# A change to a kernel

A Trainium2 kernel in Tile. Each change is traced through the code before it is run; then its result is given, and at the end why.

## The inputs

From the reference program:

~~~python
D_MODEL = 1024
BATCH = 1
SEQ = 512
DEPTH = 2
GRID_W = 64
CTX_LEN = 256
N_HEADS = 8
QK_NOPE = 64
QK_ROPE = 32
V_DIM = 64
Q_LORA = 256
KV_LORA = 128
ROPE_BASE = 10000.0
Q_BLOCK = 128
SGU_DIM = 256
SGU_HEADS = 4
CHUNK = 128
POOL_DIM = 256
POOL_WINDOWS = (2, 4, 8, 16)
N_POOL = len(POOL_WINDOWS)
POOL_GDIM = POOL_DIM // N_POOL
FOURIER_DIM = 256
FOURIER_HEADS = 4
ATTN_DIM = N_HEADS * V_DIM
MIX_DIM = ATTN_DIM + SGU_DIM + POOL_DIM + FOURIER_DIM
OFF_Q = 0
OFF_KV = OFF_Q + Q_LORA
OFF_KR = OFF_KV + KV_LORA
OFF_SGU = OFF_KR + QK_ROPE
OFF_POOL = OFF_SGU + 2 * SGU_DIM
OFF_FOURIER = OFF_POOL + POOL_DIM
IN_DIM = OFF_FOURIER + FOURIER_DIM
D_FF = ((8 * D_MODEL + 3 * 256 - 1) // (3 * 256)) * 256
LN_EPS = 1e-6
DEEPNORM_ALPHA = (2.0 * DEPTH) ** 0.25
DEEPNORM_BETA = (8.0 * DEPTH) ** -0.25
kernel_name = 'hybrid_parallel_mixer_dit'
~~~

The reference program's inputs, by name, type and shape:

~~~text
x: float32 [1, 512, 1024]
c: float32 [1, 1024]
ctx: float32 [1, 256, 1024]
c_ctx: float32 [1024]
w_mod: float32 [2, 1024, 6144]
b_mod: float32 [2, 6144]
w_in: float32 [2, 1024, 1440]
q_norm: float32 [2, 256]
w_uq: float32 [2, 256, 768]
kv_norm: float32 [2, 128]
w_uk: float32 [2, 128, 512]
w_uv: float32 [2, 128, 512]
sgu_ln_g: float32 [2, 256]
sgu_ln_b: float32 [2, 256]
w_spatial: float32 [2, 4, 128, 128]
b_spatial: float32 [2, 4, 128]
w_pool: float32 [2, 4, 64, 64]
pool_scale: float32 [2, 256]
w_fourier: float32 [2, 256, 256]
w_out: float32 [2, 1280, 1024]
ln1_g: float32 [2, 1024]
ln1_b: float32 [2, 1024]
w_ffn1: float32 [2, 1024, 2816]
w_ffn3: float32 [2, 1024, 2816]
w_ffn2: float32 [2, 2816, 1024]
ln2_g: float32 [2, 1024]
ln2_b: float32 [2, 1024]
~~~

## The kernel

This version passes the check below. Parts that the changes do not touch are left out, as marked.

~~~python
import math
from contextlib import ExitStack
import numpy as np
import concourse.bass as bass
import concourse.tile as tile
from concourse import mybir
from concourse.masks import make_identity
from concourse._compat import with_exitstack
F32 = mybir.dt.float32
F32R = mybir.dt.float32r
AF = mybir.ActivationFunctionType
ALU = mybir.AluOpType
AX = mybir.AxisListType.X
MARK = lambda label: None
P = 128
D = 1024
KD = D // P
LX, LC = 512, 256
NTX, NTC = LX // P, LC // P
NT = NTX + NTC
LJ = LX + LC
NH = 8
DFF = 2816
NF = DFF // P
ALPHA = 4.0 ** 0.25
EPS = 1e-6
QSCALE = 96.0 ** -0.5
# ... lines 28 to 33 stand in the diff
PC, PX, PL = 8, 280, 800
FX, FC = LX // 2 + 2, LC // 2 + 2
def host_tables():
    f8 = np.float64
    t = np.arange(LX)
    inv = (10000.0 ** (-np.arange(8, dtype=np.float32) / 8)).astype(np.float32)
    row = (t // 64).astype(np.float32)[:, None] * inv
    col = (t % 64).astype(np.float32)[:, None] * inv
# ... lines 42 to 44 left out
    rq = np.ones((P, LX))
    rq[64:96] = cos.T
    rq[96:128] = sin.T
    rk = np.stack([cos, sin], 0).reshape(2, NTX, P, 32).transpose(2, 0, 1, 3)
    d = np.arange(64)
    a64 = 2 * np.pi * ((d[:, None] * d[None]) % 64) / 64
    cb, sb = np.zeros((P, P)), np.zeros((P, P))
    for h in range(2):
        cb[h * 64:h * 64 + 64, h * 64:h * 64 + 64] = np.cos(a64)
        sb[h * 64:h * 64 + 64, h * 64:h * 64 + 64] = -np.sin(a64)
    def dft(L):
        n = L // 2 + 2
        tt = np.arange(L)[:, None]
        k = np.arange(n)[None]
        a = 2 * np.pi * ((tt * k) % L) / L
        c, s = np.cos(a), np.sin(a)
        s[(2 * tt * k) % L == 0] = 0.0
        c[:, L // 2 + 1:] = 0.0
        s[:, L // 2:] = 0.0
# ... lines 64 to 66 left out
    for gi, w in enumerate(POOLW):
# ... lines 68 to 77 left out
    return dict(t_rq=f4(rq), t_rk=f4(rk), t_cb=f4(np.stack([cb, sb], 1)),
                t_fx=f4(dft(LX)), t_fc=f4(dft(LC)), t_cnt=f4(cnt))
@with_exitstack
def hybrid_kernel(ctx: ExitStack, tc: tile.TileContext, out: bass.AP, g: dict):
    nc = tc.nc
    cp = ctx.enter_context(tc.tile_pool(name="cp", bufs=1))
# ... lines 84 to 93 left out
    def nm(s):
        cnt[0] += 1
        return f"{s}_{cnt[0]}"
    def U(dt=F32, n=UW):
        return up.tile([P, UW], dt, tag="U", name=nm("u"))[:, :n]
    def Y(n=512):
        return yp.tile([P, 512], F32, tag="Y", name=nm("y"))[:, :n]
    def ST(n):
        return stp.tile([P, 16], F32, tag="st", name=nm("st"))[:, :n]
    def BC():
        return U(n=D)
    def S4(n=UW):
        return sp.tile([P, UW], F32, tag="S4", name=nm("s4"))[:, :n]
    def W8():
        return wp.tile([P, 2, WW], F32R, tag="W8", name=nm("w8"))
    def PS():
        return ps1.tile([P, 512], F32, tag="S", name=nm("ps"))
    def PD():
        return ps2.tile([P, 2, 512], F32, tag="D", name=nm("pd"))
    scoped = [None]
    kT, ckvT = [], []
    def phase(kind):
        if scoped[0] is not None:
            scoped[0].__exit__(None, None, None)
            scoped[0] = None
        if kind is None:
            return
# ... lines 121 to 127 stand in the diff
        return sc[0].tile([P, UW], dt, tag="I", name=nm("i"))[:, :n]
    def FT():
        return sc[0].tile([P, UW], F32, tag="F", name=nm("f"))[:, :D]
    def E():
        return sc[0].tile([P, LJ], F32, tag="E", name=nm("e"), bufs=6)
    f = lambda ap: ap.bitcast(F32)
    A_ = nc.scalar
    V_ = nc.vector
    G_ = nc.gpsimd
    T_ = nc.tensor
    def split(hi, lo, src, hi_eng="a"):
        if hi_eng == "a":
            A_.copy(out=hi, in_=src)
        else:
            V_.tensor_copy(hi, src)
        V_.tensor_tensor(out=lo, in0=src, in1=f(hi), op=ALU.subtract)
    def mm3(ps, lh, ll, rh, rl, start, stop):
        T_.matmul(ps, lhsT=ll, rhs=rh, start=start, stop=False)
        T_.matmul(ps, lhsT=lh, rhs=rl, start=False, stop=False)
        T_.matmul(ps, lhsT=lh, rhs=rh, start=False, stop=stop)
    def wload(src, shape, scale=None):
        n = int(np.prod(shape))
        st = S4(n)
        w = W8()
        dims = " ".join(f"d{i}" for i in range(len(shape)))
        kw = {f"d{i}": s for i, s in enumerate(shape)}
        v = lambda ap: ap.rearrange(f"p ({dims}) -> p {dims}", **kw) if len(shape) > 1 else ap
        nc.sync.dma_start(out=v(st), in_=src)
        if scale is not None:
            V_.tensor_scalar(out=st, in0=st, scalar1=scale, scalar2=None, op0=ALU.mult)
        split(w[:, 0, :n], w[:, 1, :n], st)
        return v(w[:, 0, :n]), v(w[:, 1, :n])
    ident = cp.tile([P, P], F32, name="ident")
    make_identity(nc, ident)
    mhalf = cp.tile([P, 8], F32, name="mhalf")
    V_.memset(mhalf, -0.5)
    rq = cp.tile([P, LX], F32, name="rq")
    rk = cp.tile([P, 2, NTX, 32], F32, name="rk")
    cb = cp.tile([P, 2, P], F32, name="cb")
    ic = cp.tile([P, 2, 5, 8], F32, name="ic")
    modT = cp.tile([P, 2, 4, 2, KD], F32, name="modT")
    PV = cp.tile([P, 2, 41], F32, name="PV")
    sst = cp.tile([P, KD, 32], F32, name="sst")
# ... lines 171 to 176 stand in the diff
    pc = PS()
    T_.transpose(pc[:, :16], cr[:16], ident[:16, :16])
    V_.memset(sst, 0.0)
    A_.activation(out=sst[:, :, 0:2], in_=pc[:, :16].rearrange("p (s k) -> p k s", s=2), func=AF.Silu)
    def params(l):
        pr = Y(P)
# ... lines 183 to 211 stand in the diff
                    w = S4(2 * n)
                    nc.sync.dma_start(out=w, in_=src[k, :, ty, c0:c0 + 2 * n])
                    ws.append(w)
            for j in range(4):
                T_.matmul(ps[32 * j:32 * j + 32, :n], lhsT=sst[:, k, :], rhs=ws[j // 2][:, (j % 2) * n:(j % 2 + 1) * n],
                          start=(k == 0), stop=(k == KD - 1), tile_position=(0, 32 * j))
            yield
        m = Y(n)
        V_.tensor_tensor(out=m, in0=ps[:, :n], in1=bt, op=ALU.add)
        pt = None
        ni = n // P
# ... lines 223 to 229 stand in the diff
            if pt is None:
                pt = PS()
                for q in range(ni):
                    T_.transpose(pt[:, q * P:(q + 1) * P], m[:, q * P:(q + 1) * P], ident)
            pv_ = pt[:, :n].rearrange("p (i j r) -> p i j r", i=ni, j=4)
            for s in range(2):
                dst = modT[:, l, slot, s, c0 // P:c0 // P + 2 * ni].rearrange("p (j i) -> p i j", i=ni)
                if slot in (1, 3):
                    V_.tensor_scalar(out=dst, in0=pv_[:, :, 2 * i:2 * i + 2, s], scalar1=1.0, scalar2=None, op0=ALU.add)
                else:
                    V_.tensor_copy(dst, pv_[:, :, 2 * i:2 * i + 2, s])
    def run(gen):
        for _ in gen:
            pass
    filler = []
    def fill(n=1):
        while n and filler:
            try:
                next(filler[0])
                n -= 1
            except StopIteration:
                filler.pop(0)
# ... lines 252 to 262 left out
    def add(key, src, shape):
# ... lines 264 to 267 left out
        V_.tensor_tensor(out=ab[:, 0], in0=pg, in1=modT[:, l, slot + 1, s], op=ALU.mult)
        V_.tensor_tensor(out=ab[:, 1], in0=pb, in1=modT[:, l, slot + 1, s], op=ALU.mult)
        V_.tensor_tensor(out=ab[:, 1], in0=ab[:, 1], in1=modT[:, l, slot, s], op=ALU.add)
        return ab[:, 0], ab[:, 1]
    def to_hT(tiles, dst, Acol, Bcol, ks=range(KD)):
        n = len(tiles) * P
        for k in ks:
            ps = PS()
            for i, t in enumerate(tiles):
                T_.transpose(ps[:, i * P:(i + 1) * P], t[:, k * P:(k + 1) * P], ident)
            y = Y(n)
            A_.activation(out=y, in_=ps[:, :n], func=AF.Identity, scale=Acol[:, k:k + 1], bias=Bcol[:, k:k + 1])
            d = dst(k)
            split(d[:, 0], d[:, 1], y)
    def rstd(var, n, scale, out_):
        G_.tensor_scalar(out=out_, in0=var, scalar1=scale, scalar2=EPS, op0=ALU.mult, op1=ALU.add)
        G_.tensor_tensor(out=out_, in0=out_, in1=mhalf[:, :n], op=ALU.pow)
    def ln_stats(src, w):
        st = stp.tile([P, 2, 6], F32, tag="bn", name=nm("bn"))
# ... lines 287 to 289 left out
        mv = ST(3)
        V_.bn_aggr(out=mv[:, 0:2], in_=st[:, :nch].rearrange("p a b -> p (a b)"))
        rstd(mv[:, 1:2], 1, 1.0, mv[:, 2:3])
        return mv
    def gates(l, which, s, src=None):
# ... lines 295 to 297 left out
    def lnbc(name, l, scale=None, src=None):
        t = (src or BC)()
        nc.sync.dma_start(out=t, in_=g[name][l:l + 1, :].to_broadcast([P, D]))
        if scale is not None:
            A_.mul(t, t, scale)
        return t
    class Stream:
        def __init__(self, s, l):
            self.s = s
            self.nt = NTX if s == 0 else NTC
            self.L = self.nt * P
            self.jt = NTC if s == 0 else 0
            self.off = self.jt * P
        def alloc(self, n, src=None):
            r = []
            if self.s == 0:
                for _ in range(n):
                    r.append((src or U)(F32R, 1024).rearrange("p (a b) -> p a b", a=2))
            else:
                for i in range(0, n, 2):
                    t = (src or U)(F32R, 1024).rearrange("p (k a b) -> p k a b", k=2, a=2)
                    r += [t[:, j] for j in range(min(2, n - i))]
            return r
    def inproj(l, groups, make_h):
        at = {}
        ssq = ST(12)
        rs = ST(12)
        if l == 1:
            G_.memset(ssq, 0.0)
        for gi, grp in enumerate(groups):
# ... lines 328 to 334 stand in the diff
                    acc += [PS(), PS()]
            for k in range(KD):
# ... lines 337 to 343 stand in the diff
                    ts_ = slice(t * P, (t + 1) * P)
# ... lines 345 to 357 stand in the diff
            for st, t in grp:
                a = at[(st.s, t)]
                j = st.jt + t
                junk = Y(256)
                if c0 == 0:
                    A_.activation(out=junk, in_=a[:, 0:256], func=AF.Square, accum_out=ssq[:, j:j + 1])
# ... lines 364 to 369 stand in the diff
                G_.tensor_tensor(out=rs[:, i + j0:i + j1], in0=rs[:, i + j0:i + j1], in1=mhalf[:, :j1 - j0], op=ALU.pow)
            for st, t in grp:
                a = at[(st.s, t)]
                j = st.jt + t
                if c0 == 0:
                    V_.tensor_scalar(out=a[:, 0:256], in0=a[:, 0:256], scalar1=rs[:, j:j + 1], scalar2=None,
                                     op0=ALU.mult)
                V_.tensor_scalar(out=a[:, 256:384], in0=a[:, 256:384], scalar1=rs[:, 6 + j:7 + j], scalar2=None,
                                 op0=ALU.mult)
        for tp in range(2):
            krp = [at[(0, 2 * tp)][:, 384:416], at[(0, 2 * tp + 1)][:, 384:416]]
            for i, kr in enumerate(krp):
                tt = 2 * tp + i
                tmp = Y(64)
                v = lambda ap: ap.rearrange("p (h c i) -> p h c i", h=2, c=2)
                sv = v(rk[:, 1, tt])
                tv = v(tmp[:, 0:32])
                kv_ = v(kr)
                G_.tensor_tensor(out=tv[:, :, 0], in0=kv_[:, :, 1], in1=sv[:, :, 0], op=ALU.mult)
# ... lines 389 to 394 stand in the diff
        acc = {(0, 0): d0[:, 0], (0, 1): d0[:, 1], (0, 2): d1[:, 0], (0, 3): d1[:, 1]}
        if len(streams) > 1:
            for t in range(NTC):
                acc[(1, t)] = PS()
        for k in range(KD):
            if k % 2 == 0:
                w = getw(("B", l, k), 1)
            fill()
            for st in streams:
                for t in range(st.nt):
                    h = st.hT[k]
                    ts_ = slice(t * P, (t + 1) * P)
                    mm3(acc[(st.s, t)], h[:, 0, ts_], h[:, 1, ts_], w[0][:, k % 2], w[1][:, k % 2],
                        k == 0, k == KD - 1)
        sgb = Y().rearrange("p (a c) -> p a c", a=2)
        nc.sync.dma_start(out=sgb[:, 0], in_=g["sgu_ln_g"][l:l + 1, :].to_broadcast([P, 256]))
        nc.sync.dma_start(out=sgb[:, 1], in_=g["sgu_ln_b"][l:l + 1, :].to_broadcast([P, 256]))
        for st in streams:
# ... lines 413 to 421 left out
            for t in range(st.nt):
                a = acc[(st.s, t)]
                mv = ln_stats(a[:, 256:512], 256)
# ... lines 425 to 430 left out
    def chunk_c(l, streams):
        ws = [getw(("C", l, 0), 0), getw(("C", l, 4), 0)]
        for st in streams:
# ... lines 434 to 452 left out
    def chunk_d(l, streams):
        ws = [getw(("D", l, 0), 1), getw(("D", l, 4), 2)]
        pts = []
        for m in range(2):
            pt = I(n=PL)
            G_.memset(pt, 0.0)
            pts.append(pt)
            for st in streams:
                fill(2)
                ps = PS()
                ms = slice(m * P, (m + 1) * P)
                for k in range(KD):
                    h = st.hT[k]
                    w = ws[k // 4]
                    mm3(ps[:, :st.L], w[0][:, k % 4, ms], w[1][:, k % 4, ms], h[:, 0], h[:, 1], k == 0, k == KD - 1)
                o = PX if st.s == 0 else PC
                A_.copy(out=pt[:, o:o + st.L], in_=ps[:, :st.L])
        return pts
    def qkv_prep(l, streams, at):
        both = l == 0
        for st in streams:
            if st.s == 0 or both:
                st.cqT = st.alloc(2)
                for k in range(2):
                    ps = PS()
                    for t in range(st.nt):
                        T_.transpose(ps[:, t * P:(t + 1) * P], at[(st.s, t)][:, k * P:(k + 1) * P], ident)
                    split(st.cqT[k][:, 0], st.cqT[k][:, 1], ps[:, :st.L])
            sl = slice(st.off, st.off + st.L)
            ps = PS()
            for t in range(st.nt):
                T_.transpose(ps[:, t * P:(t + 1) * P], at[(st.s, t)][:, 256:384], ident)
# ... lines 485 to 494 stand in the diff
        V_.tensor_scalar(out=st4, in0=st4, scalar1=pv(l, PKV, 0), scalar2=None, op0=ALU.mult)
        wkv = W8()
        split(wkv[:, 0, :D], wkv[:, 1, :D], st4)
        vt = []
        for j in range(NT):
            ts_ = slice(j * P, (j + 1) * P)
            ps = PS()
            mm3(ps, ckvT[0][:, 0, ts_], ckvT[0][:, 1, ts_], wkv[:, 0, 512:D], wkv[:, 1, 512:D], True, True)
            v = U(F32R, 1024).rearrange("p (h a c) -> p h a c", h=NH, a=2)
            split(v[:, :, 0], v[:, :, 1], ps.rearrange("p (h c) -> p h c", h=NH))
            vt.append(v.rearrange("p h a c -> p h (a c)"))
        wq = []
        for k in range(2):
            st4 = S4(768)
            nc.sync.dma_start(out=st4, in_=g["w_uq"][l][k * P:(k + 1) * P, :])
            sc = ST(1)
            G_.tensor_scalar(out=sc, in0=pv(l, PQ, k), scalar1=QSCALE, scalar2=None, op0=ALU.mult)
            V_.tensor_scalar(out=st4, in0=st4, scalar1=sc, scalar2=None, op0=ALU.mult)
            w = W8()
            sv = st4.rearrange("p (h c) -> p h c", h=NH)
            wv = [w[:, i, :D].rearrange("p (h c) -> p h c", h=NH) for i in range(2)]
            split(wv[0][:, :, 0:96], wv[1][:, :, 0:96], sv)
            for i in range(2):
                for d_, s_ in ((96, 72), (104, 64), (112, 88), (120, 80)):
                    G_.tensor_copy(wv[i][:, :, d_:d_ + 8], wv[i][:, :, s_:s_ + 8])
            wq.append(wv)
        return vt, wkv, wq
    def make_k(hp, wkv, st):
        cs = slice(hp * P, (hp + 1) * P)
        if st.s == 1:
            ps = PS()
            mm3(ps[:, :LC], wkv[:, 0, cs], wkv[:, 1, cs], ckvT[0][:, 0, :LC], ckvT[0][:, 1, :LC], True, True)
            for i in range(2):
                kt = kT[(2 * hp + i) % 3]
                split(kt[0:64, 0, :LC], kt[0:64, 1, :LC], ps[64 * i:64 * i + 64, :LC])
            return
        pd = PD()
        for i in range(2):
            js = slice(i * 384, (i + 1) * 384)
            mm3(pd[:, i, :384], wkv[:, 0, cs], wkv[:, 1, cs], ckvT[0][:, 0, js], ckvT[0][:, 1, js], True, True)
        for i in range(2):
            src = pd[64 * i:64 * i + 64, :, :384]
            v = lambda a: kT[(2 * hp + i) % 3][0:64, a].rearrange("p (b c) -> p b c", b=2)
            split(v(0), v(1), src)
    def make_q(st, h, wq):
# ... lines 540 to 557 stand in the diff
            for i in range(2):
                t = 2 * qp + i
                ts_ = slice(t * P, (t + 1) * P)
                pd = PD()
                for c in range(2):
                    js = slice(c * 384, (c + 1) * 384)
                    mm3(pd[:, c, :384], q[:, 0, ts_], q[:, 1, ts_], kt[:, 0, js], kt[:, 1, js], True, True)
                V_.tensor_reduce(out=sm[:, i:i + 1], in_=pd[:, :, :384], axis=mybir.AxisListType.XY, op=ALU.max,
                                 negate=True)
                e = E()
                A_.activation(out=e.rearrange("p (a b) -> p a b", a=2), in_=pd[:, :, :384], func=AF.Exp,
                              bias=sm[:, i:i + 1], scale=1.0, accum_out=sm[:, 2 + i:3 + i])
                es.append(e)
        else:
            ps = PS()
            for t in range(2):
                ts_ = slice(t * P, (t + 1) * P)
                mm3(ps[:, t * 256:(t + 1) * 256], q[:, 0, ts_], q[:, 1, ts_], kt[:, 0, 0:256], kt[:, 1, 0:256],
# ... lines 576 to 579 left out
            for t in range(2):
                e = ee[:, t * 256:(t + 1) * 256]
                A_.activation(out=e, in_=ps[:, t * 256:(t + 1) * 256], func=AF.Exp,
                              bias=sm[:, t:t + 1], scale=1.0, accum_out=sm[:, 2 + t:3 + t])
                es.append(e)
        V_.reciprocal(out=rv[:, 2 * qp:2 * qp + 2, h % 2], in_=sm[:, 2:4])
# ... lines 586 to 603 left out
    def attention(st, vt, wkv, wq):
# ... lines 605 to 607 left out
        q, es, av, rv, pr = {}, {}, {}, {}, {}
        def tail(h, qp):
# ... lines 610 to 618 left out
            a = av.pop(h)
            A_.copy(out=y[0:64], in_=a[64:128, :st.L])
            V_.tensor_tensor(out=pr[hp][r0:r0 + 64], in0=a[0:64, :st.L], in1=y[0:64], op=ALU.add)
            if h % 2:
                rx = Y(st.L)
                G_.tensor_copy(rx.rearrange("p (t h c) -> p (t h) c", h=2, c=64),
                               rv[hp][:, :st.nt].rearrange("p t h -> p (t h)").unsqueeze(2)
                               .to_broadcast([P, 2 * st.nt, 64]))
                ps = PS()
                for t in range(st.nt):
                    ts_ = slice(t * P, (t + 1) * P)
                    T_.matmul(ps[:, ts_], lhsT=rx[:, ts_], rhs=ident, start=True, stop=True)
                p = pr.pop(hp)
                V_.tensor_tensor(out=p, in0=ps[:, :st.L], in1=p, op=ALU.mult)
# ... lines 633 to 637 left out
                split(m[:, 0], m[:, 1], p)
        make_k(0, wkv, st)
        q[0] = make_q(st, 0, wq)
        for i, (h, qp) in enumerate(steps):
            if h % 2 == 0 and qp == 0:
                rv[h // 2] = rvp.tile([P, NTX, 2], F32, tag="rv", name=nm("rv"))
            es[(h, qp)] = scores(st, h, qp, q[h], rv[h // 2])
            if qp == 0 and h % 2 and h < NH - 1:
                make_k(h // 2 + 1, wkv, st)
            if qp == 0 and h < NH - 1:
# ... lines 648 to 653 stand in the diff
        ws4 = S4(512)
        nc.sync.dma_start(out=ws4.rearrange("p (g q) -> p g q", g=4), in_=g["w_spatial"][l].rearrange("g p q -> p g q"))
        ps = PS()
        for i in range(4):
            T_.transpose(ps[:, i * P:(i + 1) * P], ws4[:, i * P:(i + 1) * P], ident)
        wT = W8()
        split(wT[:, 0, :512], wT[:, 1, :512], ps)
        for st in streams:
            n = st.nt
            for gi in range(4):
                gs = slice(gi * 64, gi * 64 + 64)
                ws_ = slice(gi * P, (gi + 1) * P)
                ps = PS()
                o = ps[:, :n * 64].rearrange("p (n c) -> p n c", c=64)
                mm3(o, wT[:, 0, ws_], wT[:, 1, ws_], st.vn[0][:, :, gs], st.vn[1][:, :, gs], True, True)
                V_.scalar_tensor_tensor(out=st.u[:, :, gs], in0=o, scalar=pv(l, PBS, gi), in1=st.u[:, :, gs],
                                        op0=ALU.add, op1=ALU.mult)
            for m in range(2):
                ps = PS()
                for t in range(n):
                    T_.transpose(ps[:, t * P:(t + 1) * P], st.u[:, t, m * P:(m + 1) * P], ident)
                split(st.mix[4 + m][:, 0], st.mix[4 + m][:, 1], ps[:, :st.L])
    def pool_sums(l, streams, pts):
        both = len(streams) > 1
        lo = 0 if both else PX - 8
        dds = {}
        rng = slice(lo + 8, PL - 8)
        for m in range(2):
            p, a, b = pts[m], I(n=PL), I(n=PL)
            eng = V_ if m == 0 else G_
            def add(o, i0, s0, s1, e, rows=slice(0, P)):
# ... lines 685 to 713 left out
        for gi in range(4):
# ... lines 715 to 727 left out
    def fourier(l, streams):
# ... lines 729 to 738 left out
        for st in streams:
            F = FX if st.s == 0 else FC
            tab = g["t_fx"] if st.s == 0 else g["t_fc"]
            tw = []
            for t0 in range(0, st.nt, 2):
                tw.append(wload(tab[t0 * P:(t0 + 2) * P].rearrange("(a p) c n -> p a c n", p=P), (2, 2, F)))
            Z = []
            for m in range(2):
                ms = slice(m * P, (m + 1) * P)
# ... lines 748 to 754 left out
                split(z[:, 0], z[:, 1], pd[:, :, :F])
                Z.append(z)
            for m in range(2):
                pd = PD()
                for cs in range(2):
                    for k in range(2):
                        o = cs * 512 + k * 256 + m * P
                        mm3(pd[:, cs, :F], gw[:, 0, o:o + P], gw[:, 1, o:o + P], Z[k][:, 0, cs], Z[k][:, 1, cs],
                            k == 0, k == 1)
                od = Y(F)
                A_.copy(out=od, in_=pd[:, 1, :F])
                y = Y(st.L)
                H = st.L // 2
# ... lines 768 to 776 stand in the diff
            xr = Y()
            if l == 0:
                nc.sync.dma_start(out=xr, in_=g["x" if st.s == 0 else "ctx"][0, rows, hs])
                V_.scalar_tensor_tensor(out=r[:, hs], in0=xr, scalar=ALPHA, in1=r[:, hs], op0=ALU.mult, op1=ALU.add)
            else:
                nc.sync.dma_start(out=xr, in_=xn[rows, hs])
                V_.tensor_tensor(out=r[:, hs], in0=r[:, hs], in1=xr, op=ALU.add)
        mv = ln_stats(r, D)
        V_.tensor_scalar(out=r, in0=r, scalar1=mv[:, 0:1], scalar2=mv[:, 2:3], op0=ALU.subtract, op1=ALU.mult)
        return r
    def fold2(l, st):
        return fold(l, 2, st.s, PV[:, l, PG1:PG1 + 8], PV[:, l, PB1:PB1 + 8])
    def residual(n, bc):
        y = FT()
        G_.tensor_tensor(out=y, in0=n, in1=bc[0], op=ALU.mult)
        G_.tensor_tensor(out=y, in0=y, in1=bc[1], op=ALU.add)
        return y
    def wout_mm(l, st, gp):
        acc = [PD(), PD()]
        for k in KO:
            w = getw(("O", l, st.s, gp, k))
            for i in range(2):
                t = 2 * gp + i
                ts_ = slice(t * P, (t + 1) * P)
                for hf in range(2):
                    hs = slice(hf * 512, (hf + 1) * 512)
                    mm3(acc[i][:, hf], st.mix[k][:, 0, ts_], st.mix[k][:, 1, ts_], w[0][:, hs], w[1][:, hs],
                        k == KO[0], k == KO[-1])
        return [a.rearrange("p a b -> p (a b)") for a in acc]
# ... lines 806 to 817 stand in the diff
    def wout_ffn(l, streams, final):
        chunks = ffn_chunks(l)
        X = streams[0]
        yacc = {}
        def upk(st, sl, w1, w3, d):
            n = sl.stop - sl.start
            p1, p3 = PS(), PS()
            for ps, w in ((p1, w1), (p3, w3)):
                for k in range(KD):
                    mm3(ps[:, :n], w[0][:, k], w[1][:, k], st.hT[k][:, 0, sl], st.hT[k][:, 1, sl], k == 0, k == KD - 1)
            y = Y(n)
            A_.activation(out=y, in_=p1[:, :n], func=AF.Silu)
            V_.tensor_tensor(out=y, in0=p3[:, :n], in1=y, op=ALU.mult)
            split(d[:, 0, sl], d[:, 1, sl], y)
        gbc = gates(l, 0, 0, FT)
        bc = lnbc("ln1_g", l, ALPHA, FT), lnbc("ln1_b", l, ALPHA, FT)
# ... lines 834 to 874 stand in the diff
        for ci, ch in enumerate(chunks):
            last = ci == len(chunks) - 1
            if last:
                MARK(f"ffn{l}z")
            if ci:
                aT = {st.s: st.alloc(len(ch)) for st in streams}
                for fi, ft in enumerate(ch):
# ... lines 882 to 888 stand in the diff
                    (lnbc("ln2_g", l, ALPHA), lnbc("ln2_b", l, ALPHA))
            for st in streams:
                for t in range(st.nt):
                    ts_ = slice(t * P, (t + 1) * P)
                    pd = PD()
                    ya = yacc[(st.s, t)]
                    tt = FT()
                    bn = stp.tile([P, 2, 6], F32, tag="bn", name=nm("bn")) if last else None
                    for hf in range(2):
                        hs = slice(hf * 512, (hf + 1) * 512)
                        for fi in range(len(ch)):
                            d = aT[st.s][fi]
                            mm3(pd[:, hf], d[:, 0, ts_], d[:, 1, ts_], w2[fi][0][:, hs], w2[fi][1][:, hs], fi == 0,
                                fi == len(ch) - 1)
                        if last:
                            V_.tensor_tensor(out=tt[:, hs], in0=pd[:, hf], in1=gb[st.s][:, hs], op=ALU.mult)
                            V_.tensor_tensor(out=ya[:, hs], in0=ya[:, hs], in1=tt[:, hs], op=ALU.add)
                            V_.bn_stats(out=bn[:, hf], in_=ya[:, hs])
                    if not last:
                        V_.tensor_tensor(out=tt, in0=pd.rearrange("p a b -> p (a b)"), in1=gb[st.s], op=ALU.mult)
                        G_.tensor_tensor(out=ya, in0=ya, in1=tt, op=ALU.add)
                        continue
                    mv = ST(4)
# ... lines 912 to 920 stand in the diff
                            G_.tensor_tensor(out=q, in0=q, in1=bc[1], op=ALU.add)
# ... lines 922 to 929 stand in the diff
                                      bias=mv[:, 3:4])
                        G_.tensor_tensor(out=ya[:, hs], in0=ya[:, hs], in1=bc[0][:, hs], op=ALU.mult)
                        e = V_ if t == st.nt - 1 else G_
                        e.tensor_tensor(out=ya[:, hs], in0=ya[:, hs], in1=bc[1][:, hs], op=ALU.add)
                        nc.sync.dma_start(out=out[0, rows, hs], in_=ya[:, hs])
# ... lines 935 to 941 stand in the diff
        for gi, grp in enumerate(agroups[l]):
            c0 = 0 if (l == 0 or grp[0][0].s == 0) else 256
            for k in range(0, KD, 2):
                add(("A", l, gi, k), rows(k, 2, OA + c0, NA - c0), (2, NA - c0))
        for k in range(0, KD, 2):
            add(("B", l, k), rows(k, 2, OB, NB_), (2, NB_))
        for c, o in (("D", OD), ("C", OC)):
            for k in range(0, KD, 4):
                add((c, l, k), rows(k, 4, o, 256), (4, 256))
        for st in ([C, X] if l == 0 else [X]):
            for gp in range(st.nt // 2):
                for k in KO:
                    add(("O", l, st.s, gp, k), g["w_out"][l][k * P:(k + 1) * P, :], (D,))
        for ch in ffn_chunks(l):
            for ft in ch:
                fs = slice(ft * P, (ft + 1) * P)
                for n in ("1", "3"):
                    add((n, l, ft), g["w_ffn" + n][l][:, fs].rearrange("(k p) f -> p k f", p=P), (KD, P))
            for ft in ch:
                add(("2", l, ft), g["w_ffn2"][l][ft * P:(ft + 1) * P, :], (D,))
    MARK("mods0")
    phase("inp")
    toks = {(st.s, t): I(n=D) for st, t in allg}
    def xload(hf, grp):
# ... lines 966 to 978 stand in the diff
        streams = [X, C]
# ... lines 980 to 993 stand in the diff
                    continue
                if len(st.hT) <= k:
                    st.hT += st.alloc(1 if st.s == 0 else 2)
                sl = slice(ts_[0] * P, (ts_[-1] + 1) * P)
                to_hT([toks[(st.s, t)] for t in ts_], lambda kk: st.hT[kk][:, :, sl], *AB[st.s], ks=[k])
        if l == 0:
            AB = {st.s: (modT[:, 0, 1, st.s], modT[:, 0, 0, st.s]) for st in streams}
        else:
            AB = {st.s: fold(1, 0, st.s, PV[:, 0, PG2:PG2 + 8], PV[:, 0, PB2:PB2 + 8]) for st in streams}
        act = streams if l == 0 else [X]
        for st in act:
# ... lines 1005 to 1010 stand in the diff
        chunk_b(l, act)
        MARK(f"D{l}")
        pts = chunk_d(l, act)
        MARK(f"pool{l}")
        dds = pool_sums(l, act, pts)
        MARK(f"sgu{l}")
        for st in act:
            st.mix[4:6] = st.alloc(2)
        spatial(l, act)
        MARK(f"C{l}")
        chunk_c(l, act)
        MARK(f"poolp{l}")
        for st in act:
            st.mix[6:8] = st.alloc(2)
        pool_proj(l, act, dds)
        MARK(f"four{l}")
        for st in act:
            st.mix[8:10] = st.alloc(2)
        fourier(l, act)
        fill(99)
        phase("att")
        MARK(f"qkv{l}")
# ... lines 1033 to 1043 stand in the diff
        toks = wout_ffn(l, act, last)
    phase(None)
_INS = ['x', 'c', 'ctx', 'c_ctx', 'w_mod', 'b_mod', 'w_in', 'q_norm', 'w_uq', 'kv_norm', 'w_uk', 'w_uv',
        'sgu_ln_g', 'sgu_ln_b', 'w_spatial', 'b_spatial', 'w_pool', 'pool_scale', 'w_fourier', 'w_out',
        'ln1_g', 'ln1_b', 'w_ffn1', 'w_ffn3', 'w_ffn2', 'ln2_g', 'ln2_b']
def kernel(**inputs):
    import concourse.bacc as _bacc
    from concourse.bass_utils import run_bass_kernel_spmd as _run
    nc = _bacc.Bacc("TRN2", target_bir_lowering=False, num_devices=1)
# ... lines 1053 to 1058 left out
    out = nc.dram_tensor("out_0_dram", (1, LX, D), F32, kind="ExternalOutput").ap()
# ... lines 1060 to 1063 left out
~~~

## The check

Each version is built for the chip and then run in the instruction-level simulator with its race detector on. The run must end, and the outputs must be finite and agree with the reference within bounds. A version can fail by a data race, a semaphore race, a deadlock, NaN or inf, wrong values, a read of memory that it has not written, or a refusal by the build. The simulator fills memory that was never written with NaN and refuses most reads of bytes that still belong to an earlier tile. Tile gives a tile its slot at its first write; tiles of one tag take their slots in the order in which the code first writes them, while other ready work may be reordered; a deadlock over slots is found when the kernel is built.

## Change 1, to the kernel above

~~~diff
--- before.py
+++ after.py
@@ -28,6 +28,7 @@
 POOLW = (2, 4, 8, 16)
 OA, OB, OD, OC = 0, 416, 928, 1184
 NA, NB_, ND, NC_ = 416, 512, 256, 256
+NAT = 448
 UW = 1032
 KO = (4, 5, 6, 7, 8, 9, 0, 1, 2, 3)
 WW = 1032
@@ -121,7 +122,7 @@
         scoped[0] = tc.tile_pool(name=nm(kind), bufs={"inp": 10, "att": 1, "ffn": 10}[kind], reuse_waits="tile")
         sc[0] = scoped[0].__enter__()
         if kind == "att":
-            kT[:] = [sc[0].tile([96, 2, LJ], F32R, name=nm("kT")) for _ in range(3)]
+            kT[:] = [sc[0].tile([P, 2, LJ], F32R, name=nm("kT")) for _ in range(3)]
             ckvT[:] = [sc[0].tile([P, 2, LJ], F32R, name=nm("ckvT"))]
     sc = [None]
     def I(dt=F32, n=UW):
@@ -171,6 +172,7 @@
     gd = drp.tile([2, 2, 2, D], F32, name="gd")
     xn = drp.tile([LX, D], F32, name="xn")
     xc = drp.tile([LC, D], F32, name="xc")
+    bte = [cp.tile([P, 256], F32, name=f"bte{i}") for i in range(2)]
     cr = Y(P)
     nc.sync.dma_start(out=cr[0:8], in_=g["c"].rearrange("o (k p) -> (o k) p", p=P))
     nc.sync.dma_start(out=cr[8:16], in_=g["c_ctx"].rearrange("(k p) -> k p", p=P))
@@ -183,29 +185,34 @@
         r = 0
         for n, k in (("q_norm", 2), ("kv_norm", 1), ("ln1_g", 8), ("ln1_b", 8), ("ln2_g", 8), ("ln2_b", 8),
                      ("pool_scale", 2)):
-            nc.gpsimd.dma_start(out=pr[r:r + k], in_=g[n][l:l + 1, :].rearrange("o (k p) -> (o k) p", p=P))
+            nc.sync.dma_start(out=pr[r:r + k], in_=g[n][l:l + 1, :].rearrange("o (k p) -> (o k) p", p=P))
             r += k
-        nc.gpsimd.dma_start(out=pr[r:r + 4], in_=g["b_spatial"][l])
+        nc.sync.dma_start(out=pr[r:r + 4], in_=g["b_spatial"][l])
         p = PS()
         T_.transpose(p[:, :41], pr[:41], ident[:41, :41])
         V_.tensor_copy(PV[:, l], p[:, :41])
     pv = lambda l, o, k: PV[:, l, o + k:o + k + 1]
     PQ, PKV, PG1, PB1, PG2, PB2, PPS, PBS = 0, 2, 3, 11, 19, 27, 35, 37
     def mods(l, types, c0, n, early=False):
-        bt = Y(n)
+        bt = bte.pop() if early else Y(n)
         G_.memset(bt, 0.0)
         for i, ty in enumerate(types):
             for s in range(2):
                 nc.sync.dma_start(out=bt[64 * i + s:64 * i + s + 33:32, :],
                                     in_=g["b_mod"][l, ty * D + c0:ty * D + c0 + 2 * n].rearrange("(j n) -> j n", n=n))
-        ps = PS()
         src = g["w_mod"][l].rearrange("(k p) (t c) -> k p t c", p=P, t=6)
-        for k in range(KD):
-            if early:
+        we = []
+        if early:
+            for k in range(KD):
                 w = U(n=4 * n)
                 nc.sync.dma_start(out=w.rearrange("p (t c) -> p t c", t=2),
                                   in_=src[k, :, types[0]:types[0] + 2, c0:c0 + 2 * n])
-                ws = [w[:, :2 * n], w[:, 2 * n:]]
+                we.append([w[:, :2 * n], w[:, 2 * n:]])
+            yield
+        ps = PS()
+        for k in range(KD):
+            if early:
+                ws = we[k]
             else:
                 ws = []
                 for ty in types:
@@ -223,7 +230,7 @@
         for i, ty in enumerate(types):
             if ty in (2, 5):
                 for s in range(2):
-                    nc.gpsimd.dma_start(out=gd[l, ty // 5, s].rearrange("(j n) -> j n", n=n),
+                    nc.sync.dma_start(out=gd[l, ty // 5, s].rearrange("(j n) -> j n", n=n),
                                         in_=m[64 * i + s:64 * i + s + 33:32, :])
                 continue
             slot = {0: 0, 1: 1, 3: 2, 4: 3}[ty]
@@ -328,7 +335,7 @@
             c0 = 0 if (l == 0 or grp[0][0].s == 0) else 256
             acc = []
             for i in range(0, len(grp), 2):
-                if grp[0][0].s == 0:
+                if i < 4 and (l == 0 or grp[0][0].s == 0):
                     d = PD()
                     acc += [d[:, 0], d[:, 1]]
                 else:
@@ -337,7 +344,7 @@
                 if k % 2 == 0:
                     w = getw(("A", l, gi, k), 1)
                 make_h(k, grp)
-                if l == 0 and gi == 0 and k < 4:
+                if l == 0 and k < 4:
                     fill(2)
                 for (st, t), a in zip(grp, acc):
                     h = st.hT[k]
@@ -345,13 +352,13 @@
                     mm3(a[:, c0:NA], h[:, 0, ts_], h[:, 1, ts_], w[0][:, k % 2], w[1][:, k % 2], k == 0, k == KD - 1)
             for i, ((st, t), ac) in enumerate(zip(grp, acc)):
                 if i % 2 == 0:
-                    u2 = U(n=2 * NA).rearrange("p (a n) -> p a n", a=2)
+                    u2 = U(n=2 * NAT).rearrange("p (a n) -> p a n", a=2)
                 a = u2[:, i % 2]
                 at[(st.s, t)] = a
                 if i % 2:
-                    A_.copy(out=a[:, c0:], in_=ac[:, c0:NA])
+                    A_.copy(out=a[:, c0:NA], in_=ac[:, c0:NA])
                 else:
-                    V_.tensor_copy(a[:, c0:], ac[:, c0:NA])
+                    V_.tensor_copy(a[:, c0:NA], ac[:, c0:NA])
             ahead(index[("A", l, gi, 6)] + 3)
             if l == 0 and gi == 0:
                 filler[:0] = later
@@ -364,6 +371,8 @@
                 A_.activation(out=junk[:, :P], in_=a[:, 256:384], func=AF.Square, accum_out=ssq[:, 6 + j:7 + j])
             j0 = grp[0][0].jt + grp[0][1]
             j1 = j0 + len(grp)
+            if len(grp) == NT:
+                j0, j1 = 0, NT
             for i, n in ((0, 256), (6, 128)):
                 G_.tensor_scalar(out=rs[:, i + j0:i + j1], in0=ssq[:, i + j0:i + j1], scalar1=1.0 / n, scalar2=EPS,
                                  op0=ALU.mult, op1=ALU.add)
@@ -389,6 +398,8 @@
                 G_.tensor_tensor(out=tv[:, :, 1], in0=kv_[:, :, 0], in1=sv[:, :, 1], op=ALU.mult)
                 G_.tensor_tensor(out=tmp[:, 32:64], in0=kr, in1=rk[:, 0, tt], op=ALU.mult)
                 G_.tensor_tensor(out=kr, in0=tmp[:, 0:32], in1=tmp[:, 32:64], op=ALU.add)
+        for a in at.values():
+            G_.tensor_copy(a[:, NA:NAT], a[:, 384:NA])
         return at
     def chunk_b(l, streams):
         d0, d1 = PD(), PD()
@@ -485,10 +496,10 @@
             split(ckvT[0][:, 0, sl], ckvT[0][:, 1, sl], ps[:, :st.L])
             ps = PS()
             for t in range(st.nt):
-                T_.transpose(ps[0:96, t * P:(t + 1) * P], at[(st.s, t)][:, 320:416], ident)
-            split(kT[0][64:96, 0, sl], kT[0][64:96, 1, sl], ps[64:96, :st.L])
+                T_.transpose(ps[:, t * P:(t + 1) * P], at[(st.s, t)][:, NAT - P:NAT], ident)
+            split(kT[0][64:P, 0, sl], kT[0][64:P, 1, sl], ps[64:P, :st.L])
         for i in (1, 2):
-            G_.tensor_copy(kT[i][64:96], kT[0][64:96])
+            G_.tensor_copy(kT[i][64:P], kT[0][64:P])
         st4 = S4(D)
         nc.sync.dma_start(out=st4[:, 0:512], in_=g["w_uk"][l])
         nc.sync.dma_start(out=st4[:, 512:], in_=g["w_uv"][l])
@@ -540,18 +551,17 @@
         ps = PS()
         for k in range(2):
             mm3(ps[:, :st.L], wq[k][0][:, h], wq[k][1][:, h], st.cqT[k][:, 0], st.cqT[k][:, 1], k == 0, k == 1)
-        q = U(F32R, 2 * st.L).rearrange("p (a b) -> p a b", a=2)[0:96]
+        q = U(F32R, 2 * st.L).rearrange("p (a b) -> p a b", a=2)
         if st.s == 0:
-            y, y2 = Y(), Y()
-            V_.tensor_tensor(out=y[0:96], in0=ps[0:96], in1=rq[0:96], op=ALU.mult)
-            V_.tensor_tensor(out=y2[64:96], in0=ps[96:128], in1=rq[96:128], op=ALU.mult)
-            G_.tensor_tensor(out=y[64:96], in0=y[64:96], in1=y2[64:96], op=ALU.add)
-            split(q[:, 0], q[:, 1], y[0:96])
+            y = Y()
+            V_.tensor_tensor(out=y, in0=ps, in1=rq, op=ALU.mult)
+            split(q[:, 0], q[:, 1], y)
         else:
+            q = q[0:96]
             split(q[:, 0], q[:, 1], ps[0:96, :st.L])
         return q
     def scores(st, h, qp, q, rv):
-        kt = kT[h % 3]
+        kt = kT[h % 3] if st.s == 0 else kT[h % 3][0:96]
         es = []
         sm = ST(4)
         if st.s == 0:
@@ -648,6 +658,7 @@
                 q[h + 1] = make_q(st, h + 1, wq)
             if i >= lag:
                 tail(*steps[i - lag])
+            yield
         for i in range(len(steps) - lag, len(steps)):
             tail(*steps[i])
     def spatial(l, streams):
@@ -768,9 +779,11 @@
                 V_.tensor_tensor(out=y[:, 0:H + 1], in0=pd[:, 0, 0:H + 1], in1=od[:, 0:H + 1], op=ALU.add)
                 V_.tensor_tensor(out=y[:, st.L - 1:H:-1], in0=pd[:, 0, 1:H], in1=od[:, 1:H], op=ALU.subtract)
                 split(st.mix[8 + m][:, 0], st.mix[8 + m][:, 1], y)
-    def res_ln1(l, st, t, acc, gbc):
-        r = U(n=D)
+    def res_ln1(l, st, t, acc, gbc, src):
+        r = src()
         V_.tensor_tensor(out=r, in0=acc, in1=gbc, op=ALU.mult)
+        return ln1(l, st, t, r)
+    def ln1(l, st, t, r):
         rows = slice(t * P, (t + 1) * P)
         for hf in range(2):
             hs = slice(hf * 512, (hf + 1) * 512)
@@ -806,12 +819,19 @@
     def wout_ctx(l, st):
         gbc = gates(l, 0, st.s)
         acc = wout_mm(l, st, 0)
+        rs = []
         for i in range(2):
-            n = res_ln1(l, st, i, acc[i], gbc)
+            r = U(n=D)
+            V_.tensor_tensor(out=r, in0=acc[i], in1=gbc, op=ALU.mult)
+            rs.append(r)
+        yield
+        for i in range(2):
+            n = ln1(l, st, i, rs[i])
             nc.sync.dma_start(out=xc[i * P:(i + 1) * P], in_=n)
+            yield
     def ffn_chunks(l):
         r, i = [], 0
-        for n in ([2] * 11 if l == 0 else [2] * 9 + [4]):
+        for n in [2] * 9 + [4]:
             r.append(list(range(i, i + n)))
             i += n
         return r
@@ -834,41 +854,42 @@
         a, b = fold2(l, X)
         MARK(f"wo{l}.0")
         acc = wout_mm(l, X, 0)
-        n0 = [res_ln1(l, X, i, acc[i], gbc) for i in range(2)]
-        acc = wout_mm(l, X, 1)
-        for i in range(2):
-            yacc[(0, i)] = residual(n0[i], bc)
+        n0 = [res_ln1(l, X, i, acc[i], gbc, FT) for i in range(2)]
         X.hT = X.alloc(KD)
-        to_hT(n0, lambda k: X.hT[k][:, :, 0:256], a, b)
-        n1 = [res_ln1(l, X, 2 + i, acc[i], gbc) for i in range(2)]
-        ch = chunks[0]
-        MARK(f"ffn{l}a")
         if len(streams) > 1:
             C = streams[1]
             ns = []
             for i in range(C.nt):
-                n = U(n=D)
+                n = FT()
                 nc.sync.dma_start(out=n, in_=xc[i * P:(i + 1) * P])
                 ns.append(n)
             C.hT = C.alloc(KD)
             to_hT(ns, lambda k: C.hT[k], *fold2(l, C))
-            early = (C, slice(0, 256))
-            rest = (X, slice(0, 512))
-        else:
-            early, rest = (X, slice(0, 256)), (X, slice(256, 512))
+        to_hT(n0, lambda k: X.hT[k][:, :, 0:256], a, b)
+        for i in range(2):
+            yacc[(0, i)] = residual(n0[i], bc)
+        acc = wout_mm(l, X, 1)
+        n1 = [res_ln1(l, X, 2 + i, acc[i], gbc, FT) for i in range(2)]
+        ch = chunks[0]
+        MARK(f"ffn{l}a")
+        parts = [(X, slice(0, 256))]
+        if len(streams) > 1:
+            parts.insert(0, (C, slice(0, 256)))
         aT = {st.s: st.alloc(len(ch)) for st in streams}
         w13 = []
         for fi, ft in enumerate(ch):
             w13.append((getw(("1", l, ft), 1), getw(("3", l, ft), 1)))
-            upk(*early, *w13[fi], aT[early[0].s][fi])
+        for st, sl in parts:
+            for fi, ft in enumerate(ch):
+                upk(st, sl, *w13[fi], aT[st.s][fi])
         to_hT(n1, lambda k: X.hT[k][:, :, 256:512], a, b)
+        for fi, ft in enumerate(ch):
+            upk(X, slice(256, 512), *w13[fi], aT[0][fi])
         for i in range(2):
             yacc[(0, 2 + i)] = residual(n1[i], bc)
         if len(streams) > 1:
             for i in range(2):
                 yacc[(1, i)] = residual(ns[i], bc)
-        for fi, ft in enumerate(ch):
-            upk(*rest, *w13[fi], aT[0][fi])
         MARK(f"ffn{l}")
         gb = {st.s: gates(l, 1, st.s, FT) for st in streams}
         res = {}
@@ -882,7 +903,7 @@
                     w1, w3 = getw(("1", l, ft)), getw(("3", l, ft))
                     for st in streams:
                         upk(st, slice(0, st.L), w1, w3, aT[st.s][fi])
-                    fill(2 if ci > len(chunks) - 4 else 1)
+                    fill(2)
             w2 = [getw(("2", l, ft)) for ft in ch]
             if last:
                 bc = (lnbc("ln2_g", l), lnbc("ln2_b", l)) if final else \
@@ -912,9 +933,10 @@
                     V_.bn_aggr(out=mv[:, 0:2], in_=bn.rearrange("p a b -> p (a b)"))
                     rstd(mv[:, 1:2], 1, 1.0, mv[:, 2:3])
                     rows = slice(t * P, (t + 1) * P)
+                    V_.scalar_tensor_tensor(out=mv[:, 3:4], in0=mv[:, 0:1], scalar=-1.0, in1=mv[:, 2:3],
+                                            op0=ALU.mult, op1=ALU.mult)
                     if not final:
-                        V_.tensor_scalar(out=ya, in0=ya, scalar1=mv[:, 0:1], scalar2=mv[:, 2:3], op0=ALU.subtract,
-                                         op1=ALU.mult)
+                        A_.activation(out=ya, in_=ya, func=AF.Identity, scale=mv[:, 2:3], bias=mv[:, 3:4])
                         if st.s == 0:
                             q = FT()
                             G_.tensor_tensor(out=q, in0=ya, in1=bc[0], op=ALU.mult)
@@ -922,8 +944,6 @@
                             nc.sync.dma_start(out=xn[rows], in_=q)
                         res[(st.s, t)] = ya
                         continue
-                    V_.scalar_tensor_tensor(out=mv[:, 3:4], in0=mv[:, 0:1], scalar=-1.0, in1=mv[:, 2:3],
-                                            op0=ALU.mult, op1=ALU.mult)
                     for hf in range(2):
                         hs = slice(hf * 512, (hf + 1) * 512)
                         A_.activation(out=ya[:, hs], in_=ya[:, hs], func=AF.Identity, scale=mv[:, 2:3],
@@ -935,7 +955,7 @@
         return res
     X, C = Stream(0, 0), Stream(1, 0)
     allg = [(X, t) for t in range(NTX)] + [(C, t) for t in range(NTC)]
-    agroups = [[allg[0:4], allg[4:6]], [allg[0:2], allg[2:4], allg[4:6]]]
+    agroups = [[allg], [allg[0:2], allg[2:4], allg[4:6]]]
     for l in range(2):
         wi = g["w_in"][l]
         rows = lambda k, n, c, m: wi[k * P:(k + n) * P, c:c + m].rearrange("(a p) n -> p a n", p=P)
@@ -966,13 +986,16 @@
         for st, t in grp:
             nc.sync.dma_start(out=toks[(st.s, t)][:, hf * 512:(hf + 1) * 512],
                               in_=g["x" if st.s == 0 else "ctx"][0, t * P:(t + 1) * P, hf * 512:(hf + 1) * 512])
-    def mods_b():
-        yield from mods(0, (0, 1), 512, 256, early=True)
-    run(mods(0, (0, 1), 0, 256, early=True))
     xload(0, allg[:4])
+    ma = mods(0, (0, 1), 0, 256, early=True)
+    next(ma)
     ahead(2)
-    xload(1, allg[:4])
-    filler.append(mods_b())
+    mb = mods(0, (0, 1), 512, 256, early=True)
+    xload(0, allg[4:])
+    next(mb)
+    xload(1, allg)
+    run(ma)
+    filler.append(mb)
     later = [mods(0, (2, 3), 0, 512), mods(0, (4, 5), 0, 512)]
     for l in range(2):
         last = l == 1
@@ -980,14 +1003,8 @@
         for st in streams:
             st.hT = []
         def make_h(k, grp):
-            if l == 0 and k == 4 and grp[0][0].s == 0:
+            if l == 0 and k == 4:
                 fill(1)
-                xload(0, allg[4:])
-                xload(1, allg[4:])
-                params(0)
-                params(1)
-                for t, n in ((rq, "t_rq"), (rk, "t_rk"), (cb, "t_cb"), (ic, "t_cnt")):
-                    nc.sync.dma_start(out=t, in_=g[n])
             for st in streams:
                 ts_ = [t for s_, t in grp if s_ is st]
                 if not ts_:
@@ -1005,6 +1022,11 @@
             st.mix = [None] * 10
         MARK(f"A{l}")
         at = inproj(l, agroups[l], make_h)
+        if l == 0:
+            params(0)
+            params(1)
+            for t, n in ((rq, "t_rq"), (rk, "t_rk"), (cb, "t_cb"), (ic, "t_cnt")):
+                nc.sync.dma_start(out=t, in_=g[n])
         if l == 1:
             phase("inp")
         MARK(f"B{l}")
@@ -1033,11 +1055,22 @@
         vt, wkv, wq = qkv_prep(l, streams, at)
         if l == 0:
             MARK("att0.1")
-            attention(C, vt, wkv, wq)
+            run(attention(C, vt, wkv, wq))
+            MARK("att0.0p")
+        ax = attention(X, vt, wkv, wq)
+        next(ax)
+        next(ax)
+        if l == 0:
             MARK("wo0.1")
-            wout_ctx(l, C)
+            wc = wout_ctx(l, C)
+            next(wc)
+            MARK("att0.0")
+            next(ax)
+            next(wc)
+            next(ax)
+            run(wc)
         MARK(f"att{l}.0")
-        attention(X, vt, wkv, wq)
+        run(ax)
         phase("ffn")
         if l == 0:
             filler += [mods(1, (0, 1), 0, 512), mods(1, (2, 3), 0, 512), mods(1, (4, 5), 0, 512)]
~~~

### Trace

1. Hunks, in order.
- `NAT = 448`: new width of the `at` rows.
- `kT` tiles grow from 96 to 128 partitions.
- `bte`: two `cp` tiles [P, 256].
- `params`: DMAs move from `nc.gpsimd` to `nc.sync`.
- `mods`: early calls take `bt` from `bte`, load 8 `U` tiles, yield, then take `PS()`.
- `gd` stores move to `nc.sync`.
- `inproj`: PD/PS choice by `i`, `fill` condition, `u2` of 2*NAT, `j0, j1` for six tiles, copy into `a[:, NA:NAT]`.
- `qkv_prep`: transpose of columns 320:448, `kT[..][64:P]`.
- `make_q`, `scores`: contraction 128 for X, 96 for C.
- `attention`, `wout_ctx` become generators; `res_ln1` takes `src`; `ln1` split off.
- `ffn_chunks`: `[2] * 9 + [4]` for both layers.
- `wout_ffn`: reordered, `n0`, `n1`, `ns` on tag F; `fill(2)`; final scaling on ScalarE.
- `agroups[0] = [allg]`; start-up order of `xload`, `ma`, `mb`.
- `params` and the four table loads leave `make_h` and follow `inproj`.
- `ax` and `wc` interleaved.

2. `mods` early. `bte.pop()` gives `ma` and `mb` one tile each, n = 256, matching [P, 256]. `G_.memset(bt, 0.0)` writes every byte before `in1=bt`. `w = U(n=4 * n)` is 1024 of 1032 columns. Sixteen U tiles are first written before `run(ma)` frees eight. The `bufs` of `up` is in the lines left out.

3. `fill` count for l = 0, one group. After `next(mb)`, `mb` has 8 yields left. k = 0..3 with `fill(2)` consume all 8. At k = 4, `fill(1)` in `make_h` runs the tail that writes `modT[..., 4:8]`, hits StopIteration and pops. `to_hT` for k = 4 comes after it and reads `Acol[:, 4:5]`, already written. `toks`: `xload(0, allg[:4])`, `xload(0, allg[4:])`, `xload(1, allg)` cover both halves of all six tiles.

4. PSUM in `inproj`, l = 0. i = 0, 2 take `PD()`, i = 4 takes two `PS()`. At k = 4, tag S holds two accumulators and either the `ps` of `mb` or `pt`: three. `chunk_b` holds two PD, two PS and a running filler with `ps`; two PD take 4 of the 8 banks, leaving at most 4 for S. `to_hT` at k < 4 needs one beside three held, which four slots allow. For l = 1 the X groups have i = 0 and s = 0, so PD; the C group gets PS, as before.

5. `rs` indices. `grp[0]` is (X, 0): j0 = 2, j1 = 8, replaced by `j0, j1 = 0, NT`. Columns 0:6 and 6:12 of `ssq` are written by j = 2..5 (X) and 0..1 (C). `mhalf[:, :6]` fits in 8.

6. Moved table loads: who writes `rk` before its first read? The tail of `inproj` reads it: `sv = v(rk[:, 1, tt])` in `G_.tensor_tensor(out=tv[:, :, 0], in0=kv_[:, :, 1], in1=sv[:, :, 0], ...)` and `in1=rk[:, 0, tt]`. The loop `for tp in range(2)` carries no condition on l. Before the change, `make_h` at `l == 0 and k == 4` issued `nc.sync.dma_start(out=t, in_=g[n])` for `rk`, ahead of that loop. After it, the only write stands under `if l == 0:` below `at = inproj(l, agroups[l], make_h)`. `rk = cp.tile(...)` has no memset in the printed lines. Tile tracks dependencies in code order, so the four `tt` trips of layer 0 read `rk` first and the DMA is ordered behind them as a write after read. The first read, tp = 0, i = 0, tt = 0, is of `rk[:, 1, 0]`, a tile with no write before it in code order. No schedule repairs this.

7. Consequence. The tile gets its slot at its first write, and here a read comes first. Either the read is refused as unwritten, or NaN enters `tmp`, then `kr`, the copy into `a[:, 416:448]`, `kT[64:128]` and X scores of layer 0. A builder check on a read before any write could also stop it; the Trainium skill does not say.

8. The other moved writes. `rq` is first read in `make_q`, `cb` in `fourier`, `ic` by name in the pooling code, all after the new place; those last two bodies are partly left out. `PV` is read through `pv` in `spatial`, `pool_proj` and `qkv_prep`, and in `fold` only for l = 1 or `fold2`. `mods` does not read it. These close on the `if l == 0:` block preceding `chunk_b`. `pr` to `pr` DMAs are fp32 to fp32, legal on HWDGE.

9. RoPE by contraction. `a[:, NA:NAT]` receives `a[:, 384:NA]`, 32 columns, for every tile of `at`, after the rotation; `u2` is 896 of 1032. The transpose of 320:448 puts kr on rows 64:96 and again on 96:128. `y = ps * rq` gives cos terms on 64:96 and sin times rotated q on 96:128; the product with the doubled kr sums both, equal to the removed add. For l = 1 context tiles, c0 = 256, so 320:416 is written. `make_k` writes rows 0:64, so all 128 rows of `kT` are set. C uses `q[0:96]` with `kT[..][0:96]`, rows 64:96 unrotated.

10. Interleave of `ax` and `wc`. `run(attention(C, ...))` ends before `make_k(0, wkv, X)` overwrites `kT`. `next(wc)` runs `wout_mm` and both gate products, so the two PD tiles have all readers before the first yield. `next(ax)` is called four times at most before `run(ax)`, against 16 steps. The two `rs` and `gbc` add U pressure that cannot be summed.

11. Tag F in `wout_ffn`, `bufs` 10, l = 0. First writes: `gbc`, two `bc`, two `n0`, two `ns` = 7; two `residual(n0)` = 9, after which `n0` is free (7); `n1` = 9, after which `gbc` is free (8); `residual(n1)` 9, frees one, 9, frees one (8); `residual(ns)` likewise, 8, then `bc` frees (6). Two `gb` = 8, `tt` and `q` = 10. It fits. `w13` holds four W8 tiles plus lookahead as before. The last chunk of 4 at l = 0 takes 4 + 2 U tiles for `aT`, against an unseen pool size.

12. `fill(2)` over chunks 1..9: 8×2×2 + 4×2 = 40 calls for three generators with 24 yields and three tails, so all finish before layer 1 reads `modT`. `mv = ST(4)` holds column 3; x·rstd − mean·rstd equals the removed `tensor_scalar`.

13. Weighing. The read of `rk` in step 6 is certain on every schedule and occurs at the end of the first `inproj`. A slot deadlock on tag U (steps 2, 10, 11) would come earlier, at build, but rests on lines left out. The forecast is a failure by a read of never-written memory, with NaN or a build refusal as the other forms it could take.

Verdict before the run: it reads memory that it has not written, or goes out of bounds (chance of passing: 3 in 100).

### Result

The version read memory that it had not written, or went out of bounds.

~~~text
RuntimeError: Attempt to read data for sbuf tensor rk_92 (id: 9) accessed memory that's uninitialized
~~~

## Trying a fix

Step 6 of the trace found this fault. The message's tensor `rk_92` is the `cp` tile `rk`, read by the rotation loop of layer 0. A repair has to supply the `t_rk` load ahead of that loop, and `make_h` at `k == 4` runs once there. `rq`, `cb`, `ic` and `PV` have no printed read before their loads.

~~~diff
--- before.py
+++ after.py
@@ -1006,4 +1006,5 @@
             if l == 0 and k == 4:
                 fill(1)
+                nc.sync.dma_start(out=rk, in_=g["t_rk"])
             for st in streams:
                 ts_ = [t for s_, t in grp if s_ is st]
@@ -1026,5 +1027,5 @@
             params(0)
             params(1)
-            for t, n in ((rq, "t_rq"), (rk, "t_rk"), (cb, "t_cb"), (ic, "t_cnt")):
+            for t, n in ((rq, "t_rq"), (cb, "t_cb"), (ic, "t_cnt")):
                 nc.sync.dma_start(out=t, in_=g[n])
         if l == 1:
~~~

The single group of layer 0 calls `make_h` with `k == 4` once, so `rk` is written once, before its first read, and Tile makes the rotation wait for that DMA. The patch takes no new slot, and the failing version already got past the build to a read, so slot deadlocks are unlikely. What remains is a second fault in the attention interleave or the reordered `wout_ffn` that the early stop hid. Chance of passing: 87 in 100.

The patched version passed the check.

The run confirms that loading `rk` inside `make_h`, ahead of the rotation, cures the fault; the patched version was not run on a chip. It also shows no second fault behind the first stop, though no hunk was tested alone. The patch gives up only the later place of the `t_rk` load and keeps the other three table loads after `inproj`. Another place would be just before `at = inproj(l, agroups[l], make_h)`, under `if l == 0:`.

## Why change 1 failed

The rule comes from the code: a read must follow its write in program order, since Tile draws dependencies from that order. Before the change the same reads were protected by the table loop at `k == 4` in `make_h`, which stood inside the call.

A chip would be harmed too (not run): layer 0 would rotate `kr` with stale SBUF bytes, which reach `kT` and the X scores.

The trace in hindsight. Step 6 decided it. One statement is false: step 8 says "`pr` to `pr` DMAs"; the sources are `g[n]` and `g["b_spatial"]`, and only the destination is `pr`. Step 1 is loose where it says "final scaling on ScalarE": the line that moved to ScalarE stands under `if not final:`, and the final branch used `A_.activation` already. The counts hold on recount: 8 yields in step 3, j0 = 2 and j1 = 8 in step 5, an upper bound of 10 in step 11 (`tt` is last read before `q` is written), 40 in step 12. The first result settles step 7: the build accepted the kernel and the simulator refused the read. It also excludes the slot deadlock on tag U. Steps 2, 4, 8, 10 and 11 rested partly on left-out lines: pool sizes, `steps`, the pooling and `fourier` bodies. The patched version passed with these parts in place.

To carry over. When a change moves the load of a constant table from inside a call to a place after it, list every reader of each moved tile and check that none comes before the new place in program order, with the readers inside that call and its tail included.
